# A change to a kernel

A Trainium2 kernel in Tile. Each change is traced through the code before it is run; then its result is given, and at the end why.

## The inputs

From the reference program:

~~~python
D_MODEL = 1024
BATCH = 1
SEQ = 2048
DEPTH = 1
HEAD_DIM = 64
RWKV_HEADS = 8
RWKV_WIDTH = RWKV_HEADS * HEAD_DIM
DECAY_LORA = 32
AAA_LORA = 32
ATTN_HEADS = 8
ATTN_WIDTH = ATTN_HEADS * HEAD_DIM
MIX_WIDTH = RWKV_WIDTH + ATTN_WIDTH
Q_RANK = 256
KV_RANK = 128
IDX_HEADS = 4
IDX_DIM = 64
TOPK_MAX = 256
Q_BLOCK = 128
NORM_EPS = 1e-6
LN_EPS = 1e-5
GN_EPS = 64e-5
SHIFT_SIZES = [RWKV_WIDTH, RWKV_WIDTH, RWKV_WIDTH, DECAY_LORA, AAA_LORA]
SHIFT_COLS = sum(SHIFT_SIZES)
IN_SIZES = [SHIFT_COLS, RWKV_WIDTH, Q_RANK, KV_RANK, IDX_DIM, IDX_HEADS, ATTN_WIDTH]
IN_COLS = sum(IN_SIZES)
SHIFT_SPLITS = np.cumsum(SHIFT_SIZES)[:-1].tolist()
IN_SPLITS = np.cumsum(IN_SIZES)[:-1].tolist()
kernel_name = "hymba_rwkv7_dsa_hybrid"
_drawn_inputs = setup_inputs
def setup_inputs(seed: int = 0) -> dict:
    key = jax.random.key(seed)
    ks = jax.random.split(key, 24)
    L = DEPTH
    f32 = jnp.float32
    nrm = lambda k, shape, scale: scale * jax.random.normal(k, shape, f32)
    gain = lambda k, shape: 1.0 + 0.05 * jax.random.normal(k, shape, f32)
    hd = (L, RWKV_HEADS, HEAD_DIM)
    return {
        "x": nrm(ks[0], (BATCH, SEQ, D_MODEL), 1.0),
        "norm_g": gain(ks[1], (L, D_MODEL)),
        "w_in": nrm(ks[2], (L, D_MODEL, IN_COLS), D_MODEL ** -0.5),
        "mu_shift": jax.random.uniform(ks[3], (L, SHIFT_COLS), f32),
        "w0": jax.random.uniform(ks[4], (L, RWKV_WIDTH), f32, -2.0, 2.0),
        "w_up": nrm(ks[5], (L, DECAY_LORA, RWKV_WIDTH), 0.5 * DECAY_LORA ** -0.5),
        "a0": nrm(ks[6], (L, RWKV_WIDTH), 0.5),
        "a_up": nrm(ks[7], (L, AAA_LORA, RWKV_WIDTH), 0.5 * AAA_LORA ** -0.5),
        "k_k": 0.85 + 0.05 * jax.random.normal(ks[8], hd, f32),
        "k_a": gain(ks[9], hd),
        "r_k": nrm(ks[10], hd, 0.1),
        "gn_g": gain(ks[11], hd),
        "gn_b": nrm(ks[12], hd, 0.02),
        "q_norm_g": gain(ks[13], (L, Q_RANK)),
        "kv_norm_g": gain(ks[14], (L, KV_RANK)),
        "w_uq": nrm(ks[15], (L, Q_RANK, ATTN_WIDTH), Q_RANK ** -0.5),
        "w_uk": nrm(ks[16], (L, ATTN_HEADS, KV_RANK, HEAD_DIM), KV_RANK ** -0.5),
        "w_uv": nrm(ks[17], (L, ATTN_HEADS, KV_RANK, HEAD_DIM), KV_RANK ** -0.5),
        "w_qidx": nrm(ks[18], (L, Q_RANK, IDX_HEADS * IDX_DIM), Q_RANK ** -0.5),
        "kidx_g": gain(ks[19], (L, IDX_DIM)),
        "kidx_b": nrm(ks[20], (L, IDX_DIM), 0.02),
        "w_out": nrm(ks[21], (L, MIX_WIDTH, D_MODEL), MIX_WIDTH ** -0.5),
        "final_g": gain(ks[22], (D_MODEL,)),
    }
def setup_inputs(seed=0):
    import zlib
    import numpy as np
    out = dict(_drawn_inputs(seed))
    spreads = {}
    factors = {'k_k': 200.0,
     'gn_g': 9.408,
     'gn_b': 24.479,
     'q_norm_g': 6.994,
     'kv_norm_g': 8.0,
     'kidx_g': 7.665,
     'kidx_b': 8.0,
     'w_up': 2.828,
     'k_a': 2.845,
     'r_k': 2.78}
    for name, (base, spread) in spreads.items():
        noise = np.random.default_rng([zlib.crc32(name.encode()), seed]).standard_normal(out[name].shape)
        drawn = base * np.exp(spread * noise) if base else spread * noise
        out[name] = __import__('jax').numpy.asarray(drawn.astype(out[name].dtype))
    for name, factor in factors.items():
        out[name] = (out[name] * factor).astype(out[name].dtype)
    return out
~~~

## The kernel

This version passes the check below. Parts that the changes do not touch are left out, as marked.

~~~python
from contextlib import ExitStack, contextmanager
import concourse.bass as bass
import concourse.tile as tile
from concourse import mybir
from concourse._compat import with_exitstack
F32 = mybir.dt.float32
F32R = mybir.dt.float32r
BF16 = mybir.dt.bfloat16
I32 = mybir.dt.int32
U16 = mybir.dt.uint16
F16 = mybir.dt.float16
AF = mybir.ActivationFunctionType
OP = mybir.AluOpType
AX = mybir.AxisListType
PSUM = bass.MemoryType.PSUM
T = 2048
D = 1024
NB = 16
NG = 4
KD = 8
HD = 64
NP = 4
TOPK = 256.0
BIG = 2.0 ** 100
STEPS = 12
LOW = -3.0e38
DEC = 0.6065306597126334
C_R, C_K, C_V, C_WD, C_GR, C_QD, C_KV, C_KI, C_WI, C_GA = (
    0, 512, 1024, 1536, 1600, 2112, 2368, 2496, 2560, 2564)
@with_exitstack
def kernel_body(ctx: ExitStack, tc: tile.TileContext, x, norm_g, w_in, mu_shift, w0, w_up, a0, a_up,
# ... lines 32 to 34 left out
    V, S, G, PE = nc.vector, nc.scalar, nc.gpsimd, nc.tensor
    dma = nc.sync.dma_start
    uid = [0]
    def nm(s):
        uid[0] += 1
        return f"{s}_{uid[0]}"
    consts = ctx.enter_context(tc.tile_pool(name="consts", bufs=1))
    def const(shape, dt, name):
        return consts.tile(shape, dt, name=name, tag=name)
    def dram(shape, dt, name):
        return tc.dram_tile(shape, dt, name=name)
# ... lines 46 to 56 left out
    def on_act(b):
        return b % 2 == 0
    ident = const([128, 128], F32, "ident")
    V.memset(ident, 1.0)
    G.affine_select(ident, ident, pattern=[[1, 128]], base=0, channel_multiplier=-1,
                    compare_op=OP.is_equal, fill=0.0)
# ... lines 63 to 72 left out
    def colvec(ap, n, name):
        t = const([128, n], F32, name)
        dma(t, ap.rearrange("(n p) -> p n", p=128))
        return t
# ... lines 77 to 102 left out
    def rpow(out_ap, in_ap):
        G.tensor_tensor(out_ap, in_ap, mhalf[:in_ap.shape[0], :in_ap.shape[-1]], op=OP.pow)
    def f32(ap):
        return ap.bitcast(F32)
    @contextmanager
    def later():
        old = tc.cur_priority
        tc.cur_priority = old + 1000000
        yield
        tc.cur_priority = old
    def pools(stack, name, side):
        return (stack.enter_context(tc.tile_pool(name=name, bufs=1, side=side, reuse_waits="tile")),
                stack.enter_context(tc.tile_pool(name=name + "p", bufs=1, side=side, space=PSUM, reuse_waits="tile")))
# ... lines 116 to 133 left out
    with tc.tile_pool(name="pB", bufs=1) as pb, tc.tile_pool(name="pBp", bufs=1, space=PSUM) as pbp:
        any_bad = pb.tile([128, 1], F32, name="any_bad", tag="any_bad")
        V.tensor_reduce(any_bad, bad, axis=AX.X, op=OP.max)
        rows = pbp.tile([1, 1], F32, name="rows", tag="rows")
        PE.matmul(rows, any_bad, ones1, start=True, stop=True)
        flag = pb.tile([1, 1], I32, name="flag", tag="flag")
        V.tensor_scalar(flag, rows, 0.5, None, op0=OP.is_gt)
# ... lines 141 to 143 left out
    if dbg:
        for n in dbg:
            v = locals().get(n)
            for i, t in enumerate(v if isinstance(v, list) else [v]):
# ... lines 148 to 151 left out
                o = nc.dram_tensor(f"dbg_{n}_{i}", list(t.shape), t.dtype, kind="ExternalOutput").ap()
                dma(o, t)
class NS:
    def __init__(self, d):
        self.__dict__.update(d)
def picker(e, tls, KI, wi_a, wi_s, fast):
    tc, dma, V, S, G, PE, f32, nm = e.tc, e.dma, e.V, e.S, e.G, e.PE, e.f32, e.nm
# ... lines 159 to 170 left out
        G.affine_select(cmask, cmask, pattern=[[-1, 128]], base=0, channel_multiplier=1,
                        compare_op=OP.is_ge, fill=LOW)
# ... lines 173 to 178 left out
    def queries(j):
# ... lines 180 to 186 left out
        for hp in range(2):
            pq = e.pss.tile([128, 2, 256], F32, name=nm("lg"), tag="lg", bufs=2)
# ... lines 189 to 199 left out
    def scores(b, qh, ql):
# ... lines 201 to 203 left out
        for c0 in range(0, n, 512):
            w = min(512, n - c0)
            wp = max(w, 256)
            for h in range(4):
                lg = e.pss.tile([128, 512], F32, name=nm("lg"), tag="lg", bufs=2)
# ... lines 209 to 223 left out
    def setup_fast():
        for i in range(STEPS + 1):
            V.memset(halves[:, i:i + 1], 0.5 ** (i + 1))
        V.memset(powers[:, 0:1], -1.0)
        V.memset(powers[:, 1:3], -2.0 / 3.0)
        for i in range(8):
            V.memset(iota8[:, i:i + 1], i + 1.0)
    def quick(b, xs, on_act):
        n = (b + 1) * 128
        TE = G if on_act else V
# ... lines 234 to 238 left out
        def col(i, w=1):
            return st[:, i:i + w]
# ... lines 241 to 245 left out
        V.tensor_reduce(col(0), vm, axis=AX.X, op=OP.min)
        V.tensor_reduce(col(1), vm, axis=AX.X, op=OP.max)
# ... lines 248 to 257 left out
        G.tensor_scalar(col(4, 2), col(2, 2) if on_act else col(0, 2), col(9), None, op0=OP.mult)
        G.tensor_tensor(col(4, 2), col(4, 2), col(6, 2), op=OP.mult)
# ... lines 260 to 279 left out
        V.max(out=col(32, 8), in_=xm[:, :n])
        G.tensor_scalar(col(28), col(27), -1.0, TOPK, op0=OP.mult, op1=OP.add)
        G.tensor_scalar(col(29), col(28), 8.0, None, op0=OP.min)
        V.scalar_tensor_tensor(col(40, 8), iota8, col(29), col(32, 8), op0=OP.is_equal, op1=OP.mult)
        V.tensor_reduce(col(30), col(40, 8), axis=AX.X, op=OP.add)
        th = col(30)
        V.tensor_scalar(col(40, 8), col(32, 8), th, 0.0, op0=OP.is_gt, op1=OP.add, accum_out=col(31))
        G.tensor_tensor(col(48), col(28), col(31), op=OP.subtract)
        G.tensor_scalar(col(49), col(48), -BIG, None, op0=OP.mult)
        G.tensor_scalar(col(50), col(48), 0.5, None, op0=OP.is_lt)
# ... lines 290 to 296 left out
    def exact(b, xs, on_act):
# ... lines 298 to 311 left out
        def col(i):
            return st[:, i:i + 1]
# ... lines 314 to 330 left out
        def rejected(cnt0, thr, res):
            c = st[:, cnt0:cnt0 + 16]
            if on_act:
                V.tensor_scalar(c, c, float(n), 0.5, op0=OP.add, op1=OP.mult)
            V.scalar_tensor_tensor(c, c, thr, c, op0=OP.is_lt, op1=OP.mult)
            V.tensor_reduce(col(res), c, axis=AX.X, op=OP.max)
# ... lines 337 to 341 left out
        V.scalar_tensor_tensor(low[:, :n], top[:, :n], col(34), low[:, :n], op0=OP.is_equal, op1=OP.mult)
        search(low, 16, 33, col(38) if on_act else col(37), 35)
        rejected(16, col(37), 39)
        V.tensor_tensor(col(40), col(39), col(37), op=OP.subtract)
        V.tensor_scalar(col(41), col(40), BIG, None, op0=OP.mult)
        ti = tls([128, 2], U16, "ti", 3)
        V.tensor_copy(ti[:, 1:2], col(34))
# ... lines 349 to 354 left out
        V.memset(col(42), 0.0)
        for i, c0 in enumerate(range(0, n, 512)):
            w = min(512, n - c0)
            xc = xs[:, c0:c0 + w]
# ... lines 359 to 369 left out
    def choose(js):
        for j in js:
            qh, ql = queries(j)
            for b in (2 * j, 2 * j + 1):
                xs = scores(b, qh, ql)
                with e.later():
                    (quick if fast else exact)(b, xs, e.on_act(b))
                yield
    def setup():
        setup_s()
        if fast:
            setup_fast()
    return setup, choose
def again(env):
    e = NS(env)
    with ExitStack() as st:
        e.ps_, e.pss = e.pools(st, "pS", "left")
        def tls(shape, dt, tag, bufs=1):
            return e.ps_.tile(shape, dt, name=e.nm(tag), tag=tag, bufs=bufs)
        KI = tls([128, T], F32R, "KI")
        e.G.dma_start(KI, e.d_ki)
        wi = tls([128, 2, NB, 4], F32, "wi")
        e.dma(wi, e.d_wi)
        setup, choose = picker(e, tls, KI, wi[:, 0], wi[:, 1], False)
        setup()
        for _ in choose(range(7, 0, -1)):
            pass
    with ExitStack() as st:
        env["pa"], env["ps"] = e.pools(st, "pT", "left")
        phase_t(env)
    with ExitStack() as st:
        env["pa"], env["ps"] = e.pools(st, "pW", "right")
        phase_w(env)
def phase_as(env):
    e = NS(env)
    nc, tc, pa, ps, dma, V, S, G, PE, f32, rpow, nm = (
        e.nc, e.tc, e.pa, e.ps, e.dma, e.V, e.S, e.G, e.PE, e.f32, e.rpow, e.nm)
    ident = e.ident
    def tl(shape, dt, tag, bufs=1):
        return pa.tile(shape, dt, name=nm(tag), tag=tag, bufs=bufs)
    def pst(shape, tag, bufs=1):
        return ps.tile(shape, F32, name=nm(tag), tag=tag, bufs=bufs)
    def t2(dt=F32):
        return tl([128, 512], dt, "t2", 6)
    def tls(shape, dt, tag, bufs=1):
        return e.ps_.tile(shape, dt, name=nm(tag), tag=tag, bufs=bufs)
    gb = tl([128, D], F32, "gb")
    dma(gb, bass.AP(tensor=e.norm_g.tensor, offset=e.norm_g.offset, ap=[[0, 128], [1, D]]))
    KI = tls([128, T], F32R, "KI")
    wi = tls([128, 2, NB, 4], F32, "wi")
    wi_a, wi_s = wi[:, 0], wi[:, 1]
    setup_s, choose = picker(e, tls, KI, wi_a, wi_s, True)
    carry = tl([128, 13], F32, "carry")
    V.memset(carry, 0.0)
    w2s = tl([128, 2, 512], F32R, "w2s")
    def lora_weights():
        raw = tl([128, KD, 128], F32, "wraw", 1).rearrange("p a b -> p (a b)").rearrange("p (a b) -> p a b", a=2)
        V.memset(raw, 0.0)
        for s in (0, 64):
            dma(raw[s:s + 32, 0, :], e.w_up[0])
            dma(raw[s + 32:s + 64, 1, :], e.a_up[0])
        S.activation(w2s, raw, AF.Copy)
        V.tensor_tensor(w2s[64:128], raw[64:128], f32(w2s)[64:128], op=OP.subtract)
    def load_w(cols, pad=False):
        raw = tl([128, KD, 128], F32, "wraw", 1)
        src = e.w_in[0].rearrange("(k p) c -> p k c", p=128)
        if pad:
            G.memset(raw, 0.0)
        for t0, s0, w in cols:
            dma(raw[:, :, t0:t0 + w], src[:, :, s0:s0 + w])
        wh = tl([128, KD, 128], F32R, "wh", 3)
        wl = tl([128, KD, 128], F32R, "wl", 3)
        S.activation(wh, raw, AF.Copy)
        V.tensor_tensor(wl, raw, f32(wh), op=OP.subtract)
        return wh, wl
    XH, XL = {}, {}
    def x_group(g):
# ... lines 447 to 449 left out
        for tb in range(4 * g, 4 * g + 4):
# ... lines 451 to 458 left out
            for hf in range(2):
                pt = pst([128, 4, 128], "tr", 2)
                for k in range(4):
                    kk = hf * 4 + k
                    PE.transpose(pt[:, k], xt[:, kk * 128:(kk + 1) * 128], ident)
                sl = (slice(None), slice(hf * 4, hf * 4 + 4), slice((tb % 4) * 128, (tb % 4) * 128 + 128))
                S.activation(xh[sl], pt, AF.Copy)
                V.tensor_tensor(xl[sl], pt, f32(xh)[sl], op=OP.subtract)
# ... lines 467 to 469 left out
    def x_again(g):
        XH[g] = tl([128, KD, 512], F32R, "xh", 2)
        XL[g] = tl([128, KD, 512], F32R, "xl", 2)
        G.dma_start(XH[g], e.d_x[g - 2][0])
        G.dma_start(XL[g], e.d_x[g - 2][1])
    def proj(w, g):
        wh, wl = w
        pm = pst([128, 512], "pm", 3)
        for k in range(KD):
            PE.matmul(pm, wh[:, k], XH[g][:, k], start=k == 0, stop=False)
            PE.matmul(pm, wh[:, k], XL[g][:, k], start=False, stop=False)
            PE.matmul(pm, wl[:, k], XH[g][:, k], start=False, stop=k == KD - 1)
        return pm
    def shift(pm, blk, mu, om):
        m1 = tl([128, 513], F32, "m1", 1)
        G.tensor_copy(m1[:, 0:1], carry[:, blk:blk + 1])
        S.activation(m1[:, 1:513], pm, AF.Copy, scale=mu)
        xs = t2()
        V.scalar_tensor_tensor(xs, pm, om, m1[:, 0:512], op0=OP.mult, op1=OP.add)
        G.tensor_copy(carry[:, blk:blk + 1], m1[:, 512:513])
        return xs
    def row_rsqrt(sqs, ncol, scale, eps, floor=None):
        sm = pst([128, 512], "sm", 1)
        rhs = e.ones1 if ncol == 1 else e.ones2
        for tb in range(4):
            for i, sq in enumerate(sqs):
                PE.matmul(sm[:, tb * ncol:(tb + 1) * ncol], sq[:, tb * 128:(tb + 1) * 128], rhs,
                          start=i == 0, stop=i == len(sqs) - 1)
        ss = tl([128, 16], F32, "ss", 2)
        n = 4 * ncol
        if floor is None:
            V.tensor_scalar(ss[:, :n], sm[:, :n], scale, eps, op0=OP.mult, op1=OP.add)
        else:
            V.tensor_scalar(ss[:, :n], sm[:, :n], floor, None, op0=OP.max)
        rs = tl([128, 16], F32, "rs", 2)
        rpow(rs[:, :n], ss[:, :n])
        return rs
    def row_spread(rs, ncol):
        pb = pst([128, 512], "tr", 2)
        w = 128 // ncol
        if ncol == 2:
            rx = t2()
            V.tensor_copy(rx.rearrange("p (a b) -> p a b", b=w), rs[:, :8, None].to_broadcast([128, 8, w]))
        for tb in range(4):
            src = rs[:, tb:tb + 1].to_broadcast([128, 128]) if ncol == 1 else rx[:, tb * 128:tb * 128 + 128]
            PE.transpose(pb[:, tb * 128:(tb + 1) * 128], src, ident)
        return pb
    def split_store(t, dst, sl):
        h = t2(F32R)
        l = t2(F32R)
        S.activation(h, t, AF.Copy)
        V.tensor_tensor(l, t, f32(h), op=OP.subtract)
        dma(dst[0][sl], f32(h))
        dma(dst[1][sl], f32(l))
    def index_proj(g, ws):
        t = t2()
        S.activation(t[0:68], proj(ws[0], g)[0:68], AF.Copy)
        qr, sqs = [], []
        for j in range(2):
            pm = proj(ws[1 + j], g)
            qr.append(t2())
            S.activation(qr[j], pm, AF.Copy)
        return t, qr
    def index_group(g, t, qr):
        sqs = []
        for j in range(2):
            sqs.append(t2())
            S.activation(sqs[j], qr[j], AF.Square)
        rsq = row_rsqrt(sqs, 1, 1.0 / 256, 1e-6)
# ... lines 539 to 548 left out
        ve = tl([128, 4], F32, "bve", 2)
        V.tensor_scalar(ve, mv[:, :, 1], 1e-5, None, op0=OP.add)
        rpow(rs, ve)
        for k in range(4):
            V.tensor_scalar(kn[:, k], pt[:, k][:, None, :].to_broadcast([128, 2, 64]),
                            mv[:, k, 0:1], rs[:, k:k + 1], op0=OP.subtract, op1=OP.mult)
        pk = pst([128, 512], "tr", 2)
# ... lines 556 to 558 left out
        V.tensor_scalar(kf, pk, e.kig, e.kib, op0=OP.mult, op1=OP.add)
# ... lines 560 to 563 left out
        for k in range(4):
            PE.transpose(pt[:, k], t[64:68, k * 128:(k + 1) * 128], ident[64:68, 64:68])
        S.activation(wi_a[:, 4 * g:4 * g + 4], pt, AF.Abs, scale=0.5)
        S.activation(wi_s[:, 4 * g:4 * g + 4], pt, AF.Sign)
        pb = row_spread(rsq, 1)
        for j in range(2):
            V.scalar_tensor_tensor(qr[j], qr[j], e.qgc[:, j:j + 1], pb, op0=OP.mult, op1=OP.mult)
            split_store(qr[j], e.d_cq, (slice(None), j, slice(g * 512, g * 512 + 512)))
    def lora(pm, g):
        xs = shift(pm, 12, e.mu_w, e.om_w)
# ... lines 574 to 578 left out
        V.tensor_tensor(wl, xs, f32(wh), op=OP.subtract)
        def part(p, which, bias, dst):
            def finish():
                pl = pst([128, 512], "tr", 2)
                sl = slice(p * 128, p * 128 + 128)
                PE.matmul(pl, w2s[:, which, sl], wh, start=True, stop=False)
                PE.matmul(pl, w2s[:, which, sl], wl, start=False, stop=True)
                at = t2()
                S.activation(at, pl, AF.Sigmoid, bias=bias[:, p:p + 1])
                dma(dst[p][:, g * 512:g * 512 + 512], at)
            return finish
        return [part(p, *x) for p in range(NP) for x in ((1, e.a0c, e.d_a), (0, e.w0c, e.d_sw))]
    def latent(pm, g):
        t = t2()
# ... lines 593 to 596 left out
        def finish():
            pb = row_spread(rs, 1)
            V.scalar_tensor_tensor(t, t, e.kvgc, pb, op0=OP.mult, op1=OP.mult)
            split_store(t, e.d_ckT, (slice(None), slice(g * 512, g * 512 + 512)))
            pt = pst([128, 4, 128], "tr", 2)
            for k in range(4):
# ... lines 603 to 611 left out
    def keys(p):
        def job(pm, g):
# ... lines 614 to 616 left out
            sq = t2()
            S.activation(sq, ks, AF.Square, scale=e.kkc[:, p:p + 1])
            rs = row_rsqrt([sq], 2, None, None, floor=1e-24)
            def finish():
                pb = row_spread(rs, 2)
                kk = t2()
                V.scalar_tensor_tensor(kk, ks, e.kkc[:, p:p + 1], pb, op0=OP.mult, op1=OP.mult)
                dma(e.d_kk[p][:, gsl], kk)
            return finish
        return job
    def shifted(p, blk, dst):
        def job(pm, g):
            xs = shift(pm, blk + p, e.mu_r[:, blk + p:blk + p + 1], e.om_r[:, blk + p:blk + p + 1])
            dma(dst[p][:, g * 512:g * 512 + 512], xs)
        return job
    def gate(p, dst):
        def job(pm, g):
            sg = t2()
            S.activation(sg, pm, AF.Silu)
            dma(dst[p][:, g * 512:g * 512 + 512], sg)
        return job
    jobs = dict(kv=([(0, C_KV, 128)], latent), lora=([(0, C_WD, 64), (64, C_WD, 64)], lora))
    for p in range(NP):
        c = p * 128
        jobs.update({f"r{p}": ([(0, C_R + c, 128)], shifted(p, 0, e.d_r)), f"gr{p}": ([(0, C_GR + c, 128)], gate(p, e.d_gr)),
                     f"k{p}": ([(0, C_K + c, 128)], keys(p)), f"v{p}": ([(0, C_V + c, 128)], shifted(p, 8, e.d_v)),
                     f"ga{p}": ([(0, C_GA + c, 128)], gate(p, e.d_ga))})
    def visit(gs, rounds, nxt=()):
        late = []
        for i, names in enumerate(rounds):
            some = [(load_w(jobs[n][0]), jobs[n][1]) for n in names.split()]
            for gi, g in enumerate(gs):
                for w, job in some:
                    pm = proj(w, g)
# ... lines 651 to 654 left out
                    if f:
                        late += f if isinstance(f, list) else [f]
                if i == len(rounds) - 1:
                    while late:
                        late.pop(0)()
                    if nxt:
                        x_again(nxt[gi])
            yield
    def index_weights():
        ws = [load_w([(0, C_KI, 64), (64, C_WI, 4)], pad=True)]
        if not hasattr(e, "kig"):
            e.__dict__.update(e.vectors())
            env.update(e.__dict__)
        return ws + [load_w([(0, C_QD + j * 128, 128)]) for j in range(2)]
    def mix(*gens):
        while next(gens[0], gens) is not gens:
            for x in gens[1:]:
                next(x, None)
    order = (2, 3, 0, 1)
    x_group(2)
    ws = index_weights()
    for i, g in enumerate(order):
        t, qr = index_proj(g, ws)
        if i < 3:
            x_group(order[i + 1])
        index_group(g, t, qr)
    lora_weights()
    dma(e.d_ki, f32(KI))
    dma(e.d_wi, wi)
    setup_s()
    shares = choose(range(7, 0, -1))
    for _ in range(2):
        next(shares)
    mix(visit((0, 1), ["r0 gr0 k0", "lora v0 ga0", "kv r1", "gr1 k1", "v1 ga1", "r2 gr2", "k2 v2", "ga2 r3", "gr3 k3",
                       "v3 ga3"], (2, 3)), shares)
    mix(visit((2, 3), ["r0 gr0 k0", "lora v0 ga0", "kv r1", "gr1 k1", "v1 ga1", "r2 gr2", "k2 v2", "ga2 r3", "gr3 k3",
                       "v3 ga3"]), shares)
    for _ in shares:
        pass
def phase_r(env):
    e = NS(env)
    nc, tc, pa, ps, dma, V, S, G, PE, f32, rpow, nm, ident = (
        e.nc, e.tc, e.pr, e.psr, e.dma, e.V, e.S, e.G, e.PE, e.f32, e.rpow, e.nm, e.ident)
    C = 64
    NC = 4
    W = 2 * C
    NU = 2 * NC
    HALF = (slice(0, 64), slice(64, 128))
    def tl(shape, dt, tag, bufs=1):
        return pa.tile(shape, dt, name=nm(tag), tag=tag, bufs=bufs)
    def pst(shape, tag, bufs=1):
        return ps.tile(shape, F32, name=nm(tag), tag=tag, bufs=bufs)
    restart = tl([128, NC, C], F32, "restart")
    V.memset(restart, 1.0)
    V.memset(restart[:, :, 0:1], 0.0)
    mask = tl([128, 2, 2, C], F32, "mask")
    V.memset(mask, 1.0)
    for i in range(2):
        V.memset(mask[HALF[i], i, 0], -1.0)
        for hs in HALF:
            for m, op in ((0, OP.is_gt), (1, OP.is_ge)):
                G.affine_select(mask[hs, i, m], mask[hs, i, m], pattern=[[1, C]], base=0, channel_multiplier=-1,
                                compare_op=op, fill=0.0)
    hsum = tl([128, 2, 64], F32, "hsum")
    V.memset(hsum, 0.0)
    for h in range(2):
        V.memset(hsum[HALF[h], h], 1.0)
    SB = {}
    step = [0] * NP
    for p in range(NP):
        for i in range(2):
            SB[p, i] = tl([128, 2, 64], F32, f"S{p}{i}")
            G.memset(SB[p, i], 0.0)
    fl = lambda t: t.rearrange("p a b -> p (a b)")
    def prep(tq, i):
        sl = slice(tq * W, tq * W + W)
        u = NS(dict(ps=(i, 2 + i), sl=sl, i=i))
        ld = tl([128, 5, NC, C], F32, "ld", 2)
        u.vt = tl([128, 2, C + W], F32, "vt", 2)
        for g, p in enumerate(u.ps):
            dma(ld[:, :, 2 * g:2 * g + 2].rearrange("p i a b -> p i (a b)"), e.d_rw[p][:, :, sl])
            if tq:
                dma(u.vt[:, g], e.d_v[p][:, tq * W - C:tq * W + W])
            else:
                dma(u.vt[:, g, C:], e.d_v[p][:, sl])
        if not tq:
            G.memset(u.vt[:, :, 0:C], 0.0)
        sw, kk, a, r, k = (ld[:, n] for n in range(5))
        u.r = r
        half = [slice(2 * g, 2 * g + 2) for g in range(2)]
        L = tl([128, NC, C], F32, "L")
        V.tensor_tensor_scan(fl(L), fl(restart), fl(sw), 0.0, OP.mult, OP.add)
        eL = tl([128, NC, C + 1], F32, "eL")
        G.memset(eL[:, :, 0:1], 1.0)
        S.activation(eL[:, :, 1:], L, AF.Exp, scale=-DEC)
        S.activation(L, L, AF.Exp, scale=DEC)
        u.eC = tl([128, NC], F32, "eC", 4)
        G.tensor_copy(u.eC, eL[:, :, C])
        u.X = tl([128, NC, 2, C], F32, "X", 4)
        u.BK = tl([128, NC, 2, C], F32, "BK", 2)
        bp, kp = u.BK[:, :, i], u.BK[:, :, 1 - i]
        G.tensor_tensor(bp, kk, a, op=OP.mult)
        for p, hf in zip(u.ps, half):
            V.tensor_scalar(a[:, hf], a[:, hf], e.kac[:, p:p + 1], e.oka[:, p:p + 1], op0=OP.mult, op1=OP.add)
        V.tensor_tensor(k, k, a, op=OP.mult)
        V.tensor_tensor(kp, k, L, op=OP.mult)
        G.tensor_tensor(bp, bp, L, op=OP.mult)
        V.tensor_tensor(u.X[:, :, 0], kk, eL[:, :, 0:C], op=OP.mult)
        V.tensor_tensor(u.X[:, :, 1], r, eL[:, :, 1:], op=OP.mult)
        u.E = tl([128, 2, NC, 2 * C], F32, "E", 4)
        mk = mask[:, i].rearrange("p a b -> p (a b)")[:, None, :].to_broadcast([128, NC, 2 * C])
        for h in range(2):
            pe = pst([128, NC, 2 * C], "rp", 1)
            for c in range(NC):
                PE.matmul(pe[:, c], u.BK[HALF[h], c].rearrange("p a b -> p (a b)"),
                          u.X[HALF[h], c].rearrange("p a b -> p (a b)"), start=True, stop=True)
            V.tensor_tensor(u.E[:, h], pe, mk, op=OP.mult)
        for p, hf in zip(u.ps, half):
            V.scalar_tensor_tensor(r[:, hf], r[:, hf], e.rkc[:, p:p + 1], k[:, hf], op0=OP.mult, op1=OP.mult)
        return u
    def prep2(u):
        pb = pst([128, 2, W], "rp", 1)
        PE.matmul(fl(pb), fl(hsum), fl(u.r), start=True, stop=True)
        u.bv = tl([128, 2, W], F32, "bv", 4)
        V.tensor_tensor(u.bv, pb, u.vt[:, :, C:], op=OP.mult)
        u.BT = tl([128, NC, 128], F32, "BT", 4)
        u.SV = tl([128, NC, 128], F32, "SV", 4)
        G.memset(u.SV[HALF[u.i]], 0.0)
        pt = pst([128, NC, 128], "rp", 1)
        for c in range(NC):
            PE.transpose(pt[:, c], u.BK[:, c].rearrange("p a b -> p (a b)"), ident)
        S.activation(u.BT, pt, AF.Copy)
        pt = pst([128, NC, 128], "rp", 1)
        for c in range(NC):
            g, o = divmod(c, 2)
            if u.i:
                PE.transpose(pt[0:64, c], u.vt[:, g, (o + 1) * C:(o + 2) * C], ident)
            else:
                PE.transpose(pt[:, c], u.vt[:, g, o * C:o * C + 128], ident)
        hs = HALF[1 - u.i]
        S.activation(u.SV[hs], pt[hs], AF.Copy)
    def inverse(us):
        du = e.dram([2, 2, NU, 32, 32], F32, nm("du"))
        dx = e.dram([2, 2, NU, 32, 32], F32, nm("dx"))
        A = tl([128, 32, 32], F32, "A")
        for i, u in enumerate(us):
            for k in range(2):
                ps_ = slice(64 * i + k * 32, 64 * i + k * 32 + 32)
                dma(du[k, i].rearrange("u s t -> s u t"),
                    u.E[ps_, :, :, k * 32:k * 32 + 32].rearrange("s h c t -> s (h c) t"))
        for j in range(4):
            dma(A[32 * j:32 * j + 32], du.rearrange("k i u s t -> (k i u) s t"))
        Xr = tl([128, 8, 32], F32, "Xr")
        G.memset(Xr, 0.0)
        for j in range(4):
            G.memset(Xr.rearrange("p i t -> p (i t)")[32 * j:32 * j + 32, j:256:36], 1.0)
        tmp = tl([128, 8, 32], F32, "Xtmp")
        for s in range(31):
            m, w = s // 4 + 1, 31 - s
            G.tensor_tensor(tmp[:, :m, :w], Xr[:, :m, s:s + 1].to_broadcast([128, m, w]),
                            A[:, s:s + 1, s + 1:].to_broadcast([128, m, w]), op=OP.mult)
            G.tensor_tensor(Xr[:, :m, s + 1:], Xr[:, :m, s + 1:], tmp[:, :m, :w], op=OP.add)
        dv = dx.rearrange("k i u (r j) t -> j (k i u) r t", j=4)
        for j in range(4):
            dma(dv[j], Xr[32 * j:32 * j + 32])
        TT = tl([128, NU, 64], F32, "TT", 2)
        for i in range(2):
            G.memset(TT[64 * i + 32:64 * i + 64, :, 0:32], 0.0)
            for k in range(2):
                dma(TT[64 * i + 32 * k:64 * i + 32 * k + 32, :, k * 32:k * 32 + 32],
                    dx[k, i].rearrange("u s t -> s u t"))
        return TT
    def merge(us, TT):
        XT = tl([128, NU, 32], F32, "XT")
        pm = tl([128, NU, 32], F32, "pm")
        pp = pst([128, NU, 32], "ch0", 1)
        q = [slice(32 * n, 32 * n + 32) for n in range(4)]
        for i, u in enumerate(us):
            V.transpose(XT[q[2 * i]], TT[q[2 * i], :, 0:32])
            for v in range(NU):
                PE.matmul(pp[q[2 * i + 1], v], u.E[q[2 * i], v // NC, v % NC, 32:64], XT[q[2 * i], v],
                          start=True, stop=True)
            S.activation(pm[q[2 * i + 1]], pp[q[2 * i + 1]], AF.Copy)
        pq = pst([128, NU, 32], "ch0", 1)
        for i, u in enumerate(us):
            for v in range(NU):
                PE.matmul(pq[q[2 * i], v], pm[q[2 * i + 1], v], TT[q[2 * i + 1], v, 32:64], start=True, stop=True)
            S.activation(TT[q[2 * i], :, 32:64], pq[q[2 * i]], AF.Copy)
    def chain(us, TT, y, g, o):
        c = 2 * g + o
        ch = "ch0"
        S0, S1 = [], []
        for u in us:
            p = u.ps[g]
            S0.append(SB[p, step[p] % 2])
            step[p] += 1
            S1.append(SB[p, step[p] % 2])
        flat = lambda t: t.rearrange("p a b -> p (a b)")
        def read(plane, tag):
            pr = pst([128, 128], tag, 1)
            for i, u in enumerate(us):
                for h in range(2):
                    PE.matmul(pr[HALF[i], HALF[h]], u.E[:, h, c, plane * C:plane * C + C], u.SV[:, c, HALF[h]],
                              start=h == 0, stop=False, skip_group_check=True)
                PE.matmul(pr[HALF[i]], u.X[:, c, plane], flat(S0[i]), start=False, stop=True, skip_group_check=True)
            return pr
        R = tl([128, 128], F32, "R", 2)
        V.tensor_copy(R, read(0, ch))
        pz = pst([128, 128], ch, 1)
        SP = []
        for i, u in enumerate(us):
            SP.append(tl([128, 2, 64], F32, "SP", 4))
            S.activation(SP[i], S0[i], AF.Copy, scale=u.eC[:, c:c + 1])
            for h in range(2):
                PE.matmul(pz[HALF[i], HALF[h]], TT[HALF[i], h * NC + c], R[HALF[i], HALF[h]], start=True, stop=True)
            S.activation(u.SV[HALF[i], c], pz[HALF[i]], AF.Copy, scale=-1.0)
        pS = pst([128, 2, 64], ch, 1)
        for i, u in enumerate(us):
            for h in range(2):
                PE.matmul(pS[HALF[h], i], u.BT[:, c, HALF[h]], u.SV[:, c, HALF[h]], start=True, stop=True)
            for h in range(2):
                hs = HALF[h]
                V.scalar_tensor_tensor(S1[i][hs, h], pS[hs, i], u.eC[hs, c:c + 1], SP[i][hs, h],
                                       op0=OP.mult, op1=OP.add)
        S.activation(y[:, c], read(1, "py"), AF.Copy)
    def tail(us, y):
        yv = y.rearrange("t c (h i) -> t (c h) i", h=2)
        st = tl([128, 3, NU], F32, "gst", 2)
        V.tensor_reduce(st[:, 0], yv, axis=AX.X, op=OP.add)
        V.tensor_scalar(st[:, 0], st[:, 0], 1.0 / 64, None, op0=OP.mult)
        bc = lambda a: a[:, :, None].to_broadcast([128, NU, 64])
        V.tensor_tensor(yv, yv, bc(st[:, 0]), op=OP.subtract)
        sq = tl([128, NU, 64], F32, "ysq")
        S.activation(sq, yv, AF.Square)
        V.tensor_reduce(st[:, 1], sq, axis=AX.X, op=OP.add)
        V.tensor_scalar(st[:, 1], st[:, 1], 1.0 / 64, 64e-5, op0=OP.mult, op1=OP.add)
        rpow(st[:, 2], st[:, 1])
        V.tensor_tensor(yv, yv, bc(st[:, 2]), op=OP.mult)
        pt = pst([128, NC, 2, C], "py", 1)
        for c in range(NC):
            PE.transpose(pt[:, c].rearrange("p a b -> p (a b)"), y[:, c], ident)
        for i, u in enumerate(us):
            yo = tl([128, 2, W], F32, "yo", 1)
            gr = tl([128, 2, W], F32, "gr")
            for g, p in enumerate(u.ps):
                dma(gr[:, g], e.d_gr[p][:, u.sl])
                S.activation(yo[:, g].rearrange("p (a b) -> p a b", a=2), pt[:, 2 * g:2 * g + 2, i], AF.Identity,
                             scale=e.gng[:, p:p + 1], bias=e.gnb[:, p:p + 1])
            G.tensor_tensor(yo, yo, u.bv, op=OP.add)
            G.tensor_tensor(yo, yo, gr, op=OP.mult)
            for g, p in enumerate(u.ps):
                dma(e.d_y[p][:, u.sl], yo[:, g])
    def prepare(n):
        us = [prep(n, i) for i in range(2)]
        TT = inverse(us)
        for u in us:
            prep2(u)
        return us, TT
    N = T // W
    nxt = prepare(0)
    for n in range(N):
        us, TT = nxt
        merge(us, TT)
        if n + 1 < N:
            nxt = prepare(n + 1)
        y = tl([128, NC, 128], F32, "y", 2)
        for o in range(2):
            for g in range(2):
                chain(us, TT, y, g, o)
        with e.later():
            tail(us, y)
def phase_t(env):
    e = NS(env)
    nc, tc, pa, ps, dma, V, S, G, PE, f32, rpow, nm, ident = (
        e.nc, e.tc, e.pa, e.ps, e.dma, e.V, e.S, e.G, e.PE, e.f32, e.rpow, e.nm, e.ident)
    QB = 2
    W = QB * 128
    def tl(shape, dt, tag, bufs=1):
        return pa.tile(shape, dt, name=nm(tag), tag=tag, bufs=bufs)
    def pst(shape, tag, bufs=1):
        return ps.tile(shape, F32, name=nm(tag), tag=tag, bufs=bufs)
    ckT = [tl([128, T], F32R, f"ckT{i}") for i in range(2)]
    ck = [tl([128, NB, 128], F32R, f"ck{i}") for i in range(2)]
    for i in range(2):
        G.dma_start(ckT[i], e.d_ckT[i])
        G.dma_start(ck[i], e.d_ck[i])
    tr = lambda: tl([128, 512], F32, "sc", 10)
    wuk = tr().rearrange("p (h d) -> p h d", h=8)
    dma(wuk, e.w_uk[0].rearrange("h r d -> r h d"))
    wuq = [tr() for k in range(2)]
    for k in range(2):
        dma(wuq[k], e.w_uq[0, k * 128:k * 128 + 128, :])
    wuv = tr().rearrange("p (h d) -> p h d", h=8)
    dma(wuv, e.w_uv[0].rearrange("h r d -> r h d"))
    ukT = tr().rearrange("p (a b) -> p a b", a=NP)
    uqT = [tr().rearrange("p (a b) -> p a b", a=NP) for k in range(2)]
    pt = pst([128, 4, 128], "tr", 2)
    for p in range(NP):
        PE.transpose(pt[:, p], wuk[:, 2 * p:2 * p + 2].rearrange("p a b -> p (a b)"), ident)
    S.activation(ukT, pt, AF.Copy, scale=0.125)
    for k in range(2):
        pt = pst([128, 4, 128], "tr", 2)
        for p in range(NP):
            PE.transpose(pt[:, p], wuq[k][:, p * 128:p * 128 + 128], ident)
        S.activation(uqT[k], pt, AF.Copy)
    wch = tl([128, 2, 8, 128], F32R, "wch")
    wcl = tl([128, 2, 8, 128], F32R, "wcl")
    for k in range(2):
        for h in range(2):
            hs = slice(h * 64, h * 64 + 64)
            pt = pst([128, 4, 128], "tr", 2)
            for p in range(NP):
                PE.matmul(pt[:, p], uqT[k][hs, p], ukT[hs, p], start=True, stop=True)
            S.activation(wch[:, k, h::2], pt, AF.Copy)
            V.tensor_tensor(wcl[:, k, h::2], pt, f32(wch)[:, k, h::2], op=OP.subtract)
    uvh = tl([128, NP, 3, 64], F32R, "uvh")
    uvl = tl([128, NP, 3, 64], F32R, "uvl")
    for h in range(2):
        S.activation(uvh[:, :, 2 * h], wuv[:, h::2], AF.Copy)
# ... lines 974 to 978 left out
    G.affine_select(sel0, sel0, pattern=[[2, 2], [1, 2], [0, 64]], base=0, channel_multiplier=-1,
                    compare_op=OP.is_equal, fill=0.0)
# ... lines 981 to 983 left out
    def group(g):
        gsl = slice(g * W, g * W + W)
        cqs[g] = []
        for i in range(2):
            c = tl([128, 2, W], F32R, f"cq{i}", 1)
            G.dma_start(c, e.d_cq[i][:, :, gsl])
            cqs[g].append(c)
    def mask_in(g):
        for qb in range(QB * g, QB * g + QB):
            mks[qb] = tl([128, T], BF16, "mk", 3)
            dma(mks[qb][:, :(qb + 1) * 128], e.d_mask[qb])
    def onto(g, p):
# ... lines 996 to 999 left out
        ql = tl([128, 2, W], F32R, "ql", 2)
        pq = pst([128, 2, W], "om", 1)
        for h in range(2):
            for k in range(2):
                PE.matmul(pq[:, h], wch[:, k, 2 * p + h], cq[0][:, k], start=k == 0, stop=False)
                PE.matmul(pq[:, h], wch[:, k, 2 * p + h], cq[1][:, k], start=False, stop=False)
                PE.matmul(pq[:, h], wcl[:, k, 2 * p + h], cq[0][:, k], start=False, stop=k == 1)
        S.activation(qh, pq, AF.Copy)
        V.tensor_tensor(ql, pq, f32(qh), op=OP.subtract)
        return qh, ql
    def attend(g, p, qh, ql):
# ... lines 1011 to 1013 left out
        sums = tl([128, QB, 2], F32, "sums", 2)
        rs = tl([128, QB, 2, 2], F32R, "rs", 2)
        sums4 = tl([128, QB, 2, 4], F32, "sums4", 2)
        for q in range(QB):
# ... lines 1018 to 1020 left out
            PR = []
            for h in range(2):
                parts = []
                mx = tl([128, 8], F32, "mx", 4)
                for nt, c0 in enumerate(range(0, n, 512)):
                    w = min(512, n - c0)
                    wp = max(w, 256)
                    pS = pst([128, 512], "s", 2)
                    PE.matmul(pS[:, :wp], qh[:, h, qs], ckT[0][:, c0:c0 + wp], start=True, stop=False)
                    PE.matmul(pS[:, :wp], qh[:, h, qs], ckT[1][:, c0:c0 + wp], start=False, stop=False)
                    PE.matmul(pS[:, :wp], ql[:, h, qs], ckT[0][:, c0:c0 + wp], start=False, stop=True)
                    sc = tl([128, 512], F32, "sc", 10)
                    V.tensor_tensor_reduce(out=sc[:, :w], in0=pS[:, :w], in1=mks[qb][:, c0:c0 + w],
                                           scale=1.0, scalar=LOW, op0=OP.add, op1=OP.max,
                                           accum_out=mx[:, nt:nt + 1])
                    parts.append((sc, w))
                nt = len(parts)
                V.tensor_reduce(mx[:, 4:5], mx[:, :nt], axis=AX.X, op=OP.max, negate=True)
                for i, (sc, w) in enumerate(parts):
                    S.activation(sc[:, :w], sc[:, :w], AF.Exp, bias=mx[:, 4:5], accum_out=sums4[:, q, h, i:i + 1])
                V.tensor_reduce(sums[:, q, h:h + 1], sums4[:, q, h, :nt], axis=AX.X, op=OP.add)
                PR.append(parts)
            po = pst([128, 2, 128], "om", 1)
            for kb in range(0, qb + 1, 2):
# ... lines 1045 to 1054 left out
                for i in range(m):
                    rh = th[:, i].rearrange("p a b -> p (a b)")
                    PE.matmul(pof, ck[0][:, kb + i], rh, start=kb + i == 0, stop=False)
                    PE.matmul(pof, ck[1][:, kb + i], rh, start=False, stop=False)
                for i in range(m):
                    rl = tw[:, i].rearrange("p a b -> p (a b)")
                    PE.matmul(pof, ck[0][:, kb + i], rl, start=False, stop=kb + i == qb)
            S.activation(oh[:, :, qs], po, AF.Copy)
            V.tensor_tensor(ol[:, :, qs], po, f32(oh)[:, :, qs], op=OP.subtract)
# ... lines 1064 to 1071 left out
        S.activation(rh, rsT, AF.Copy)
        PE.matmul(pb, sel, rh, start=True, stop=True)
        ga = tl([128, W], F32, "ga", 1)
        dma(ga, e.d_ga[p][:, gsl])
        V.tensor_tensor(ga, ga, pb, op=OP.mult)
        for h in range(2):
            uh = uvh[:, p, h:h + 2].rearrange("p a b -> p (a b)")
            ul = uvl[:, p, h:h + 2].rearrange("p a b -> p (a b)")
            PE.matmul(pv, uh, oh[:, h], start=h == 0, stop=False)
            PE.matmul(pv, uh, ol[:, h], start=False, stop=False)
            PE.matmul(pv, ul, oh[:, h], start=False, stop=h == 1)
        V.tensor_tensor(ga, ga, pv, op=OP.mult)
        dma(e.d_y[4 + p][:, gsl], ga)
    items = [(g, p) for g in range(T // W) for p in range(NP)]
    nxt = onto(*items[0])
    for i, (g, p) in enumerate(items):
        if p == 0:
            mask_in(g)
        cur = nxt
        if i + 1 < len(items):
            nxt = onto(*items[i + 1])
        attend(g, p, *cur)
def phase_w(env):
    e = NS(env)
    nc, tc, pa, ps, dma, V, S, G, PE, f32, rpow, nm, ident = (
        e.nc, e.tc, e.pa, e.ps, e.dma, e.V, e.S, e.G, e.PE, e.f32, e.rpow, e.nm, e.ident)
    def tl(shape, dt, tag, bufs=1):
        return pa.tile(shape, dt, name=nm(tag), tag=tag, bufs=bufs)
    def pst(shape, tag, bufs=1):
        return ps.tile(shape, F32, name=nm(tag), tag=tag, bufs=bufs)
# ... lines 1102 to 1111 left out
    for tb in range(NB):
# ... lines 1113 to 1119 left out
        V.tensor_tensor(yl, yr, f32(yh), op=OP.subtract)
        xr = tl([128, D], F32, "xr", 1)
        dma(xr, e.x[0, ts, :])
        for hf in range(2):
            ds = slice(hf * 512, hf * 512 + 512)
            po = pst([128, 512], "po", 3)
            for m in range(8):
                PE.matmul(po, yh[:, m], wh[:, m, ds], start=m == 0, stop=False)
                PE.matmul(po, yh[:, m], wl[:, m, ds], start=False, stop=False)
            for m in range(8):
                PE.matmul(po, yl[:, m], wh[:, m, ds], start=False, stop=m == 7)
            V.tensor_tensor(xr[:, ds], po, xr[:, ds], op=OP.add)
        st = tl([128, 4], F32, "st", 3)
# ... lines 1133 to 1137 left out
_INS = ['x', 'norm_g', 'w_in', 'mu_shift', 'w0', 'w_up', 'a0', 'a_up', 'k_k', 'k_a', 'r_k', 'gn_g', 'gn_b',
        'q_norm_g', 'kv_norm_g', 'w_uq', 'w_uk', 'w_uv', 'w_qidx', 'kidx_g', 'kidx_b', 'w_out', 'final_g']
_OUTS = [((1, 2048, 1024), 'float32')]
def kernel(**inputs):
    import numpy as _np
    import concourse.bacc as _bacc
    import concourse.tile as _tile
    from concourse import mybir as _mybir
    from concourse.bass_utils import run_bass_kernel_spmd as _run
    nc = _bacc.Bacc("TRN2", target_bir_lowering=False, num_devices=1)
    arrays, args = {}, []
    for name in _INS:
        a = _np.ascontiguousarray(inputs[name])
        arrays[f"in_{name}_dram"] = a
        args.append(nc.dram_tensor(f"in_{name}_dram", a.shape, _mybir.dt.from_np(a.dtype), kind="ExternalInput").ap())
    for i, (shape, dtype) in enumerate(_OUTS):
        dt = _mybir.dt.from_np(_np.dtype(dtype))
        args.append(nc.dram_tensor(f"out_{i}_dram", shape, dt, kind="ExternalOutput").ap())
    with _tile.TileContext(nc, schedule_with_timeline_sim=True) as tc:
        kernel_body(tc, *args)
    r = _run(nc, [arrays], core_ids=[0])
    return r.results[0]["out_0_dram"]
~~~

## The check

Each version is built for the chip and then run in the instruction-level simulator with its race detector on. The run must end, and the outputs must be finite and agree with the reference within bounds. A version can fail by a data race, a semaphore race, a deadlock, NaN or inf, wrong values, a read of memory that it has not written, or a refusal by the build. The simulator fills memory that was never written with NaN and refuses most reads of bytes that still belong to an earlier tile. Tile gives a tile its slot at its first write; tiles of one tag take their slots in the order in which the code first writes them, while other ready work may be reordered; a deadlock over slots is found when the kernel is built. The race detector takes semaphore waits and drains, with what follows from them, as order. Queue order serves between TensorE's matmuls and transposes, except in the row-tile case below; on another engine it does not order a compute instruction's write after an earlier compute instruction's read, whatever the distance. It also counts as data races, when nothing orders them, two engines on one PSUM bank and 32-partition quadrant, reads included; two matmuls from different row tiles of one tiling mode into one bank and quadrant; and two Pool instructions in which different Q7 cores both read or both write the same 16 partitions, the cores being counted from each operand's start partition. A wait on an engine's compute instruction covers its earlier compute instructions. Most reads of SBUF or PSUM bytes last written under another tensor's name are refused, padding included.

## Change 1, to the kernel above

~~~diff
--- before.py
+++ after.py
@@ -700,6 +700,7 @@
     W = 2 * C
     NU = 2 * NC
     HALF = (slice(0, 64), slice(64, 128))
+    ORDER = mybir.DependencyInfo(mybir.DependencyClass.NoSync, mybir.DependencyReason.DATA)
     def tl(shape, dt, tag, bufs=1):
         return pa.tile(shape, dt, name=nm(tag), tag=tag, bufs=bufs)
     def pst(shape, tag, bufs=1):
@@ -719,14 +720,12 @@
     V.memset(hsum, 0.0)
     for h in range(2):
         V.memset(hsum[HALF[h], h], 1.0)
-    SB = {}
-    step = [0] * NP
-    for p in range(NP):
-        for i in range(2):
-            SB[p, i] = tl([128, 2, 64], F32, f"S{p}{i}")
-            G.memset(SB[p, i], 0.0)
+    SB = []
+    for j in range(2):
+        SB.append(tl([128, 2, 2, 64], F32, f"S{j}"))
+        G.memset(SB[j], 0.0)
     fl = lambda t: t.rearrange("p a b -> p (a b)")
-    def prep(tq, i):
+    def prep(tq, i, eC):
         sl = slice(tq * W, tq * W + W)
         u = NS(dict(ps=(i, 2 + i), sl=sl, i=i))
         ld = tl([128, 5, NC, C], F32, "ld", 2)
@@ -748,7 +747,7 @@
         G.memset(eL[:, :, 0:1], 1.0)
         S.activation(eL[:, :, 1:], L, AF.Exp, scale=-DEC)
         S.activation(L, L, AF.Exp, scale=DEC)
-        u.eC = tl([128, NC], F32, "eC", 4)
+        u.eC = eC[:, i]
         G.tensor_copy(u.eC, eL[:, :, C])
         u.X = tl([128, NC, 2, C], F32, "X", 4)
         u.BK = tl([128, NC, 2, C], F32, "BK", 2)
@@ -780,6 +779,8 @@
         u.BT = tl([128, NC, 128], F32, "BT", 4)
         u.SV = tl([128, NC, 128], F32, "SV", 4)
         G.memset(u.SV[HALF[u.i]], 0.0)
+        bk = u.BK.rearrange("p c a b -> p c (a b)")
+        G.tensor_tensor(bk, bk, u.eC[:, :, None].to_broadcast([128, NC, 2 * C]), op=OP.mult)
         pt = pst([128, NC, 128], "rp", 1)
         for c in range(NC):
             PE.transpose(pt[:, c], u.BK[:, c].rearrange("p a b -> p (a b)"), ident)
@@ -827,7 +828,7 @@
     def merge(us, TT):
         XT = tl([128, NU, 32], F32, "XT")
         pm = tl([128, NU, 32], F32, "pm")
-        pp = pst([128, NU, 32], "ch0", 1)
+        pp = pst([128, NU, 32], "ch", 1)
         q = [slice(32 * n, 32 * n + 32) for n in range(4)]
         for i, u in enumerate(us):
             V.transpose(XT[q[2 * i]], TT[q[2 * i], :, 0:32])
@@ -835,48 +836,47 @@
                 PE.matmul(pp[q[2 * i + 1], v], u.E[q[2 * i], v // NC, v % NC, 32:64], XT[q[2 * i], v],
                           start=True, stop=True)
             S.activation(pm[q[2 * i + 1]], pp[q[2 * i + 1]], AF.Copy)
-        pq = pst([128, NU, 32], "ch0", 1)
+        pq = pst([128, NU, 32], "ch", 1)
         for i, u in enumerate(us):
             for v in range(NU):
                 PE.matmul(pq[q[2 * i], v], pm[q[2 * i + 1], v], TT[q[2 * i + 1], v, 32:64], start=True, stop=True)
             S.activation(TT[q[2 * i], :, 32:64], pq[q[2 * i]], AF.Copy)
-    def chain(us, TT, y, g, o):
-        c = 2 * g + o
-        ch = "ch0"
-        S0, S1 = [], []
-        for u in us:
-            p = u.ps[g]
-            S0.append(SB[p, step[p] % 2])
-            step[p] += 1
-            S1.append(SB[p, step[p] % 2])
-        flat = lambda t: t.rearrange("p a b -> p (a b)")
+    def chain(us, TT, eC, y, n, o):
+        j = (2 * n + o) % 2
+        S0, S1 = SB[j], SB[1 - j]
+        slots = [(i, g, h) for g in range(2) for h in range(2) for i in range(2)]
         def read(plane, tag):
-            pr = pst([128, 128], tag, 1)
-            for i, u in enumerate(us):
-                for h in range(2):
-                    PE.matmul(pr[HALF[i], HALF[h]], u.E[:, h, c, plane * C:plane * C + C], u.SV[:, c, HALF[h]],
-                              start=h == 0, stop=False, skip_group_check=True)
-                PE.matmul(pr[HALF[i]], u.X[:, c, plane], flat(S0[i]), start=False, stop=True, skip_group_check=True)
+            pr = pst([128, 2, 128], tag, 1)
+            first = {}
+            for i, g, h in slots:
+                m = PE.matmul(pr[HALF[i], g, HALF[h]], us[i].X[HALF[h], 2 * g + o, plane], S0[HALF[h], i, g],
+                              start=i not in first, stop=False, skip_group_check=True)
+                if i in first:
+                    tc.add_manual_dep(m.ins, first[i].ins.name, ORDER, reason="first of its half")
+                else:
+                    first[i] = m
+            for i, g, h in slots:
+                m = PE.matmul(pr[HALF[i], g, HALF[h]], us[i].E[:, h, 2 * g + o, plane * C:plane * C + C],
+                              us[i].SV[:, 2 * g + o, HALF[h]], start=False, stop=True, skip_group_check=True)
+                tc.add_manual_dep(m.ins, first[i].ins.name, ORDER, reason="first of its half")
             return pr
-        R = tl([128, 128], F32, "R", 2)
-        V.tensor_copy(R, read(0, ch))
-        pz = pst([128, 128], ch, 1)
-        SP = []
+        R = tl([128, 2, 128], F32, "R", 2)
+        V.tensor_copy(R, read(0, "ch"))
+        SP = tl([128, 2, 2, 64], F32, "SP", 2)
+        V.tensor_tensor(SP, S0, eC.rearrange("p i (g o) -> p i g o", o=2)[:, :, :, o:o + 1].to_broadcast([128, 2, 2, 64]),
+                        op=OP.mult)
+        pz = pst([128, 2, 128], "ch", 1)
+        for i, g, h in slots:
+            PE.matmul(pz[HALF[i], g, HALF[h]], TT[HALF[i], h * NC + 2 * g + o], R[HALF[i], g, HALF[h]],
+                      start=True, stop=True)
         for i, u in enumerate(us):
-            SP.append(tl([128, 2, 64], F32, "SP", 4))
-            S.activation(SP[i], S0[i], AF.Copy, scale=u.eC[:, c:c + 1])
-            for h in range(2):
-                PE.matmul(pz[HALF[i], HALF[h]], TT[HALF[i], h * NC + c], R[HALF[i], HALF[h]], start=True, stop=True)
-            S.activation(u.SV[HALF[i], c], pz[HALF[i]], AF.Copy, scale=-1.0)
-        pS = pst([128, 2, 64], ch, 1)
-        for i, u in enumerate(us):
-            for h in range(2):
-                PE.matmul(pS[HALF[h], i], u.BT[:, c, HALF[h]], u.SV[:, c, HALF[h]], start=True, stop=True)
-            for h in range(2):
-                hs = HALF[h]
-                V.scalar_tensor_tensor(S1[i][hs, h], pS[hs, i], u.eC[hs, c:c + 1], SP[i][hs, h],
-                                       op0=OP.mult, op1=OP.add)
-        S.activation(y[:, c], read(1, "py"), AF.Copy)
+            S.activation(u.SV[HALF[i], o::2], pz[HALF[i]], AF.Copy, scale=-1.0)
+        pS = pst([128, 2, 2, 64], "ch", 1)
+        for i, g, h in slots:
+            PE.matmul(pS[HALF[h], i, g], us[i].BT[:, 2 * g + o, HALF[h]], us[i].SV[:, 2 * g + o, HALF[h]],
+                      start=True, stop=True)
+        V.tensor_tensor(S1, pS, SP, op=OP.add)
+        S.activation(y[:, o::2], read(1, "py"), AF.Copy)
     def tail(us, y):
         yv = y.rearrange("t c (h i) -> t (c h) i", h=2)
         st = tl([128, 3, NU], F32, "gst", 2)
@@ -905,22 +905,22 @@
             for g, p in enumerate(u.ps):
                 dma(e.d_y[p][:, u.sl], yo[:, g])
     def prepare(n):
-        us = [prep(n, i) for i in range(2)]
+        eC = tl([128, 2, NC], F32, "eC", 2)
+        us = [prep(n, i, eC) for i in range(2)]
         TT = inverse(us)
         for u in us:
             prep2(u)
-        return us, TT
+        return us, TT, eC
     N = T // W
     nxt = prepare(0)
     for n in range(N):
-        us, TT = nxt
+        us, TT, eC = nxt
         merge(us, TT)
         if n + 1 < N:
             nxt = prepare(n + 1)
         y = tl([128, NC, 128], F32, "y", 2)
         for o in range(2):
-            for g in range(2):
-                chain(us, TT, y, g, o)
+            chain(us, TT, eC, y, n, o)
         with e.later():
             tail(us, y)
 def phase_t(env):
~~~

### Trace

1. The diff, hunk by hunk.
- Hunk 1: defines `ORDER`, a NoSync DATA dependency.
- Hunk 2: the state becomes two tiles `S0`, `S1` of [128, 2, 2, 64], zeroed on GpSimd; `prep` takes `eC`.
- Hunk 3: `u.eC` becomes the view `eC[:, i]` of a shared tile.
- Hunk 4: `prep2` multiplies `u.BK` in place by `u.eC` on GpSimd before the transposes.
- Hunk 5: `merge` renames the PSUM tag "ch0" to "ch".
- Hunk 6: `chain` handles both g at once. `read` uses `pr` [128, 2, 128] with eight `X`·`S0` matmuls of K=64, then eight `E`·`SV` matmuls of K=128, with manual edges. `R`, `SP`, `pz`, `pS` grow; tags "ch" and "py".
- Hunk 7: `prepare` allocates `eC` [128, 2, 4] with bufs=2; the loop calls `chain(us, TT, eC, y, n, o)`.

2. State ping-pong. `j = (2 * n + o) % 2` equals o. With N = 2048/128 = 16:
- n=0, o=0 reads `SB[0]` (zeros) and writes `SB[1]`.
- n=0, o=1 reads `SB[1]` and writes `SB[0]`.
- n=7 and n=15 repeat this pair.

Head pair p = `u.ps[g]` = i + 2g, so `S[:, i, g]` holds pair p, with head h on partitions `HALF[h]`. Is `S0` still intact for the last `read(1, "py")`? `V.tensor_tensor(S1, pS, SP, op=OP.add)` writes only `S1`, so the old state survives until the next call.

3. `eC`. `G.tensor_copy(u.eC, eL[:, :, C])` writes `eC[:, 0]` and `eC[:, 1]` in the two `prep` calls, before `prep2` and `chain` read them. Two tiles are live, n and n+1, against bufs=2. Tile n+2 is first written in `prepare(n + 2)`, traced after the chains of n, so the slot is freed by earlier code. The view `"p i (g o) -> p i g o"` at index o picks c = 2g+o, the same column as the old `u.eC[:, c:c + 1]`.

4. Scaling `BK`. Does the in-place multiply spoil `E`? The `pe` matmuls in `prep` read `u.BK` earlier in program order, and Tile tracks that write after read on the tile. `BK` has key channels on partitions. After `PE.transpose(pt[:, c], u.BK[:, c]...)` they lie on the free axis of `BT`, and `BT[:, c, HALF[h]]` as lhsT puts them on the partitions `HALF[h]` of `pS`. The old code scaled `pS[hs, i]` by `u.eC[hs, c:c + 1]` per partition. Scaling before the product is the same arithmetic: S1 = eC·(BTᵀ·SV) + eC·S0. GpSimd reads SBUF only and all operands start at partition 0, so each Q7 core stays on its own 16 partitions.

5. PSUM space and shapes. `pr` and `pz` are 2·128·4 = 1024 bytes per partition and `pS` is 2·2·64·4 = 1024 bytes. Each fits one 2 KiB bank. The tag count is unchanged: "rp", "ch", "py". SBUF: the states fall from 8·512 to 2·1024 bytes, `R` rises by 1024, `SP` stays at 2048. The net is smaller.

6. Written-bits in `read`. `slots` runs (i,g,h) = (0,0,0), (1,0,0), (0,0,1), (1,0,1), (0,1,0), (1,1,0), (0,1,1), (1,1,1). Only the first two carry `start=True`. The Trainium skill, PSUM — Partial Sum Buffer, states that a first matmul clears the bits of the whole bank on the quadrants it writes. It also states that a later one overwrites where the bit is clear and adds where it is set. (0,0,0) clears quadrants 0–1 and (1,0,0) clears quadrants 2–3. The six others use disjoint columns g·128 + h·64 and overwrite. The second loop then adds on those columns. If an `E` matmul came before its `X` partner, the sum would be the same. The edges to `first[i]` keep the clear in front. The values are right.

7. Row tiles in `read`. The new lines are `PE.matmul(pr[HALF[i], g, HALF[h]], us[i].X[HALF[h], 2 * g + o, plane], S0[HALF[h], i, g], ...)`. The Trainium skill, TensorE: Matmul & The Clock Gate, states that the row position follows the start partition of the SBUF operands and the column position follows the output's start partition. By hand for n=0, o=0, plane 0, all with K=64, M=64, N=64:
- (0,0,0): rows 0–63, output partitions 0–63, columns 0–63.
- (1,0,0): rows 0–63, output partitions 64–127, columns 0–63.
- (0,0,1): rows 64–127, output partitions 0–63, columns 64–127.
- (1,0,1): rows 64–127, output partitions 64–127, columns 64–127.

The first and third are different row tiles of the same 64×64 mode. They write one bank, quadrants 0–1. Does anything order them? The edge that the diff adds is `tc.add_manual_dep(m.ins, first[i].ins.name, ORDER, ...)`, and `ORDER` is NoSync, which gives issue order and no semaphore. Their columns are disjoint, and between two TensorE instructions Tile gives queue order only. The Trainium skill, PSUM — Partial Sum Buffer, states that different row tiles cannot access one bank at once, that software must synchronise them, and that such writes raised the collision error. The check counts this pair as a data race, and queue order does not serve across row tiles. The inputs of (0,0,1) are the same tiles `X` and `S0` as those of (0,0,0), so its own operands add no wait that covers (0,0,0). The old line `PE.matmul(pr[HALF[i]], u.X[:, c, plane], flat(S0[i]), ...)` contracted over all 128 partitions, from row 0, and so had no second row tile. The pair recurs for i=1, for g=1, and in all 64 calls of `read`. This is a race on the first chain.

8. The other matmul groups.
- `pz[HALF[i], g, HALF[h]]` takes rows `HALF[i]` and writes partitions `HALF[i]`. Different row tiles land in different quadrants, so no pair meets.
- `pS[HALF[h], i, g]` has K=128 from row 0. Each matmul starts and stops alone, and cleared bits leave data in place.
- The `E` matmuls are K=128, a different tiling mode from the `X` ones.

9. Remaining reads. `S.activation(u.SV[HALF[i], o::2], pz[HALF[i]], ...)` fills c = o and o+2 from g = 0, 1. `y[:, o::2]` is filled the same way, so both o cover all four c before `tail`. `V.tensor_tensor(SP, S0, ...)` has two SBUF inputs from partition 0, and `V.tensor_tensor(S1, pS, SP, ...)` has one PSUM input. Each "ch" tile is read out before the next is written: `pr` to `R`, `pz` to `SV`, `pS` to `S1`. The slot chain has no cycle.

10. Weighing. Arithmetic, slots, space and written-bits close in steps 2 to 6, 8 and 9. The argument order of `add_manual_dep` and the view forms show no printed ground for a refusal at build. The fault of step 7 likely needs no particular schedule, since both row tiles write the same bank and quadrants and neither the NoSync edge nor their shared inputs put a semaphore between them. It should be met at n=0, o=0, in `read(0, "ch")`. The forecast is a data race on the PSUM bank of `pr`.

Verdict before the run: it fails with a data race (chance of passing: 10 in 100).

### Result

The version failed with a data race.

~~~text
PsumBankConflict: PSUM bank conflict (core 0): PE WRITE(py_1318_7861) and the earlier PE WRITE(py_1318_7861) both use PSUM bank 7, partitions 64-95, and nothing orders them: the earlier instruction is PE instruction #3352 and engine PE is only synchronized with PE instructions through #3341. PSUM collision: two Tensor Engine matmuls from different row tiles (stationary operands at SBUF partitions 0 and 64, tiling mode 64x64) write the same PSUM bank quadrant (partitions 64-127 and 64-127) without ordering. The PE array runs different row tiles of one tiling mode concurrently; on trn2 this is NRT error 1004 (PSUM_COLLISION) at 4 or more fp32 columns per matmul and silently wrong sums at 1-2 columns.
Prior Instruction I-7863 :  PE Matmult wait:S[DVE_49]>=1136 out=[dt.float32@py_1318_7861_set+16384:[[256, 64], [1, 64]]] in=[dt.float32@S0_1232_7354_set+128:[[256, 64], [1, 64]], dt.float32@X_1248_7412_set+64:[[512, 64], [1, 64]]] start_tensor_calc=True stop_tensor_calc=False tile_size=(64, 64) tile_position=(0, 64) 
Current Instruction I-7865 :  PE Matmult out=[dt.float32@py_1318_7861_set+16448:[[256, 64], [1, 64]]] in=[dt.float32@S0_1232_7354_set+16512:[[256, 64], [1, 64]], dt.float32@X_1248_7412_set+32832:[[512, 64], [1, 64]]] start_tensor_calc=False stop_tensor_calc=False tile_size=(64, 64) tile_position=(64, 64) 
~~~

## Trying a fix

Step 7 found this. In `read(1, "py")` at plane 1 and c = 0, I-7863 is slot (1,0,0) at row 0 and I-7865 is slot (1,0,1) at row 64. Both write the `py` tile's partitions 64-127 without a wait. The `X` reads must contract over all 128 partitions.

~~~diff
--- before.py
+++ after.py
@@ -723,5 +723,5 @@
     SB = []
     for j in range(2):
-        SB.append(tl([128, 2, 2, 64], F32, f"S{j}"))
+        SB.append(tl([128, 2, 2, 128], F32, f"S{j}"))
         G.memset(SB[j], 0.0)
     fl = lambda t: t.rearrange("p a b -> p (a b)")
@@ -849,6 +849,6 @@
             pr = pst([128, 2, 128], tag, 1)
             first = {}
-            for i, g, h in slots:
-                m = PE.matmul(pr[HALF[i], g, HALF[h]], us[i].X[HALF[h], 2 * g + o, plane], S0[HALF[h], i, g],
+            for i, g in ((0, 0), (1, 0), (0, 1), (1, 1)):
+                m = PE.matmul(pr[HALF[i], g], us[i].X[:, 2 * g + o, plane], S0[:, i, g],
                               start=i not in first, stop=False, skip_group_check=True)
                 if i in first:
@@ -863,7 +863,8 @@
         R = tl([128, 2, 128], F32, "R", 2)
         V.tensor_copy(R, read(0, "ch"))
-        SP = tl([128, 2, 2, 64], F32, "SP", 2)
-        V.tensor_tensor(SP, S0, eC.rearrange("p i (g o) -> p i g o", o=2)[:, :, :, o:o + 1].to_broadcast([128, 2, 2, 64]),
-                        op=OP.mult)
+        SP = tl([128, 2, 2, 64], F32, "SP", 1)
+        ev = eC.rearrange("p i (g o) -> p i g o", o=2)
+        for hs in HALF:
+            V.tensor_tensor(SP[hs], S0[hs, :, :, hs], ev[hs, :, :, o:o + 1].to_broadcast([64, 2, 2, 64]), op=OP.mult)
         pz = pst([128, 2, 128], "ch", 1)
         for i, g, h in slots:
@@ -876,5 +877,6 @@
             PE.matmul(pS[HALF[h], i, g], us[i].BT[:, 2 * g + o, HALF[h]], us[i].SV[:, 2 * g + o, HALF[h]],
                       start=True, stop=True)
-        V.tensor_tensor(S1, pS, SP, op=OP.add)
+        for hs in HALF:
+            V.tensor_tensor(S1[hs, :, :, hs], pS[hs], SP[hs], op=OP.add)
         S.activation(y[:, o::2], read(1, "py"), AF.Copy)
     def tail(us, y):
~~~

Each `X` matmul now has K=128 from row 0, like the `E` matmuls, so `read` has one row tile. The off-diagonal blocks of both state tiles stay zero after the memset, so the heads do not mix. The states take 4096 bytes and `SP` 1024, so with `R` at 2048 the total equals that of the kernel before the change. One `SP` slot suffices, since the next `SP` needs the finished `S1`. A fault hidden later remains the risk. Chance of passing: 85 in 100.

The patched version passed the check.

The run confirms that the patched `read` raises no race and gives values within bounds; it was not run on a chip. The patch cures the fault. It gives up the compact state, the single Vector instruction for `SP` and for `S1`, and the second `SP` slot; no run tested that slot cut alone. "The `X` reads must contract over all 128 partitions" is too strong: separate PSUM tiles or a semaphore would also serve. The printed code shows no other place to mend.

## Why change 1 failed

The deciding rule is that row tiles of one tiling mode run concurrently and may not share a bank quadrant unordered. The message states it, and the Trainium skill, PSUM — Partial Sum Buffer, agrees, with error 1004 at 4 or more fp32 columns. At 64 columns a chip would be harmed too (not run). The original kernel was protected by `flat(S0[i])`, read over 128 partitions with zeros off the diagonal.

The trace in hindsight. Step 7 decided it, with the real cause. Step 10 is false in the call that it names, "in `read(0, "ch")`": the message reports plane 1 on the `py` tile. Its n=0, o=0 fits: counting names from `S0_1232`, `X_1248` is the i=1 `X` of `prepare(0)`. The message does not show why the "ch" call, earlier in the code, went unreported. It does settle step 10's doubt: the build accepted `add_manual_dep` and the views. The patched version keeps the `BK` scaling, the shared `eC`, `pz` and `pS`, which supports steps 3, 4 and 8 in the simulator.

To carry over. When a change splits a matmul into row tiles, such as K=64 halves read from partitions 0 and 64, list each matmul's operand start partition against its output bank and quadrant. Where two row tiles of one tiling mode share a bank and quadrant, put the outputs in separate PSUM tiles or in different quadrants, order the matmuls with a semaphore, or contract over all the rows in one matmul; disjoint columns and a NoSync edge do not order them.
